# A change to a kernel

A Trainium2 kernel in raw Bass for eight cores. Each change is traced through the code before it is run; then its result is given, and at the end why.

## The inputs

From the reference program:

~~~python
D_MODEL = 2048
BATCH = 32
SEQ = 256
DEPTH = 2
DEC_BATCH = 2
DEC_SEQ = 1024
GRID_W = 64
D_MIX = D_MODEL
D_A = D_MIX // 2
D_B = D_MIX // 4
D_C = D_MIX - D_A - D_B
LRU_BLOCKS = 8
LRU_BW = D_A // LRU_BLOCKS
LRU_C = 8.0
CONV_A_W = 4
FNET_GROUPS = 4
FNET_GW = D_B // FNET_GROUPS
CONV_C_W = 31
D_IN = 2 * D_A + D_B + 2 * D_C
D_FF = ((8 * D_MODEL + 3 * 256 - 1) // (3 * 256)) * 256
N_MOD = 6
EPS = 1e-6
def setup_inputs(seed: int = 0) -> dict:
    key = jax.random.key(seed)
    ks = jax.random.split(key, 32)
    f32 = jnp.float32
    def nrm(k, shape, scale):
        return jax.random.normal(k, shape, f32) * scale
    a0 = jax.random.uniform(ks[12], (DEPTH, 2, D_A), f32, minval=0.9, maxval=0.999)
    return {
        "x_prompt": nrm(ks[0], (BATCH, SEQ, D_MODEL), 1.0),
        "x_sample": nrm(ks[1], (DEC_BATCH, DEC_SEQ, D_MODEL), 1.0),
        "c": nrm(ks[2], (DEC_BATCH, D_MODEL), 1.0),
        "state_lru": nrm(ks[3], (DEC_BATCH, DEPTH, 2, D_A), 1.0),
        "c_ctx": nrm(ks[4], (D_MODEL,), 1.0),
        "w_mod": nrm(ks[5], (DEPTH, D_MODEL, N_MOD * D_MODEL), 0.5 * D_MODEL ** -0.5),
        "b_mod": nrm(ks[6], (DEPTH, N_MOD * D_MODEL), 0.02),
        "norm_mix": 1.0 + nrm(ks[7], (DEPTH, D_MODEL), 0.02),
        "norm_ffn": 1.0 + nrm(ks[8], (DEPTH, D_MODEL), 0.02),
        "w_in": nrm(ks[9], (DEPTH, D_MODEL, D_IN), D_MODEL ** -0.5),
        "conv_a_w": nrm(ks[10], (DEPTH, CONV_A_W, D_A), CONV_A_W ** -0.5),
        "conv_a_b": nrm(ks[11], (DEPTH, D_A), 0.02),
        "lru_wa": nrm(ks[13], (DEPTH, 2, LRU_BLOCKS, LRU_BW, LRU_BW), LRU_BW ** -0.5),
        "lru_ba": nrm(ks[14], (DEPTH, 2, D_A), 0.02),
        "lru_wx": nrm(ks[15], (DEPTH, 2, LRU_BLOCKS, LRU_BW, LRU_BW), LRU_BW ** -0.5),
        "lru_bx": nrm(ks[16], (DEPTH, 2, D_A), 0.02),
        "lru_lam": jnp.log(a0) - jnp.log1p(-a0),
        "conv_c_w": nrm(ks[17], (DEPTH, CONV_C_W, D_C), CONV_C_W ** -0.5),
        "conv_c_b": nrm(ks[18], (DEPTH, D_C), 0.02),
        "ln_c_g": 1.0 + nrm(ks[19], (DEPTH, D_C), 0.02),
        "ln_c_b": nrm(ks[20], (DEPTH, D_C), 0.02),
        "out_norm": 1.0 + nrm(ks[21], (DEPTH, D_MIX), 0.02),
        "w_out": nrm(ks[22], (DEPTH, D_MIX, D_MODEL), D_MIX ** -0.5),
        "w_gu": nrm(ks[23], (DEPTH, D_MODEL, 2 * D_FF), D_MODEL ** -0.5),
        "w_down": nrm(ks[24], (DEPTH, D_FF, D_MODEL), D_FF ** -0.5),
        "final_norm": 1.0 + nrm(ks[25], (D_MODEL,), 0.02),
    }
~~~

## The kernel

This version passes the check below. Parts that the changes do not touch are left out, as marked.

~~~python
import math
from contextlib import ExitStack
import numpy as np
import concourse.bass as bass
import concourse.mybir as mybir
from concourse.bass_utils import run_bass_kernel_spmd
F32 = mybir.dt.float32
BF16 = mybir.dt.bfloat16
AF = mybir.ActivationFunctionType
ALU = mybir.AluOpType
D = 2048
NT = 1280
SEG = 256
NSEG = 5
L = 2
D_A, D_B, D_C = 1024, 512, 512
D_IN = 3584
D_FF = 5632
NHT = D_FF // 128
EPS = 1e-6
CH = [(0, 512), (512, 512), (1024, 256)]
CHSEG = [(0, 2), (2, 2), (4, 1)]
CJ = [0, 0, 1]
BLK = 4096
XW, MW = 21790, 10240
FTO = [0, 1, 2, 3, 4, 5, 6, 7, 8, 9, 13, 14, 15, 10, 11, 12]
PV_LAYER = [("nm", 16), ("nf", 16), ("caw", 32), ("cab", 8), ("ba", 16), ("bx", 16), ("lam", 16),
            ("ccb", 4), ("lng", 4), ("lnb", 4), ("on", 16), ("bmod", 96)]
PV_OFF = {}
# ... lines 30 to 36 left out
NPV = _o
HEAD = 3
COLS = {"out1": 3072, "inB": 2048, "dgC": 31 * 128}
def mods_after(l, at):
    k = at[0]
    if k == "start":
        return [(0, at[1])]
    if k == "A":
        return [(0, 16 + 2 * at[1] + at[2])] if l == 0 else []
    if k == "C":
        return [(0, 32 + at[1])] if l == 0 else []
    if k == "out1":
        return [(0, 36 + at[1] // 2)] if l == 0 and at[1] % 2 else []
    t = at[1]
    if l:
        return []
    if t < 4:
        return [(0, 40 + 2 * t), (0, 41 + 2 * t)]
    if t < 12:
        return [(1, 2 * (t - 4)), (1, 2 * (t - 4) + 1)]
    return [(1, 16 + t - 12)]
def ffn_nk(q):
    return 8 if q < 5 else 4
def ffn_order(q):
    ts = [q * 8 + tl for tl in range(ffn_nk(q))]
    if q == 0:
        return [(t, c) for c in range(3) for t in ts[:HEAD]] + [(t, c) for t in ts[HEAD:] for c in range(3)]
    return [(t, c) for t in ts for c in range(3)]
FFN_ALL = [tc for q in range(6) for tc in ffn_order(q)]
def plan():
    ev = []
    def use(b, few):
        ev.append((b, True, few))
        ev.append((b, False, few))
    for l in range(L):
        if l == 0:
            for i in range(16):
                for m in mods_after(0, ("start", i)):
                    use(("mod",) + m, False)
        ev.append((("inA", l, 0), True, True))
        for n in range(8):
            ev.append((("inA", l, n), False, True))
            if n < 7:
                ev.append((("inA", l, n + 1), True, True))
            for m in mods_after(l, ("A", n, 0)):
                use(("mod",) + m, True)
            use(("inB", l, n) if n < 4 else ("P", l, n - 4), True)
            for m in mods_after(l, ("A", n, 1)):
                use(("mod",) + m, True)
        for i, b in enumerate([("inC", 0), ("inC", 1), ("dgC", 0), ("inC", 2), ("dgC", 1), ("inC", 3), ("dgC", 2), ("dgC", 3)]):
            use((b[0], l, b[1]), True)
            if i % 2:
                for m in mods_after(l, ("C", i // 2)):
                    use(("mod",) + m, True)
        for q in range(8):
            use(("out1", l, q), True)
            for m in mods_after(l, ("out1", q)):
                use(("mod",) + m, True)
        for flag in (True, False):
            for r in range(2):
                ev.append((("outC", l, r), flag, True))
        for q in range(6):
            for t, c in ffn_order(q):
                if c == 0:
                    ev.append((("gu", l, t), True, False))
                if c == 2:
                    ev.append((("gu", l, t), False, False))
                    for m in mods_after(l, ("F", t)):
                        use(("mod",) + m, False)
            if q < 5:
                for r in range(4):
                    use(("down", l, q, r), False)
        for flag in (True, False):
            for r in range(2):
                ev.append((("down5", l, r), flag, False))
    return ev
def slots(ev):
    ends = {b: i for i, (b, begins, few) in enumerate(ev) if not begins}
    free = [-1] * 5
    out = {}
    for i, (b, begins, few) in enumerate(ev):
        if begins:
            s = min(range(3 if few else 5), key=lambda j: (free[j], j))
            assert free[s] < i
            free[s] = ends[b]
            out[b] = s
    return out
def ffn_of(b):
    if b[0] == "mod":
        return 0 if b[1] or b[2] >= 40 else None
    return b[1] if b[0] in ("gu", "down", "down5") else None
class Sig:
    def __init__(self, sem, counts):
        self.sem, self.counts, self.n, self.known = sem, counts, 0, bool(counts)
    def inc(self, *key, by=1):
        self.n += by
        self.counts[key] = self.n
        return self.sem, by
    def at(self, *key):
        return self.sem, self.counts[key] if self.known else self.counts.get(key, 1)
SIGNALS = [
    "pv", "cv", "h0", "mk", "dsm", "id", "post", *("xin%d" % i for i in range(16)), *("w%d" % i for i in range(5)),
    "lw0", "lw1", "yout", "xst",
    "init", "scv", "mod", "modv", "amod", "lrup", "lrupd", "scth", "xpos",
    "sq", "cs", "rsq", "rec", "dgr", "bc", "rst", "nmt", "hb", "hbv",
    "xa", "xpad", "ph", "conv", "xcb", "gate", "th", "ex", "as2", "sqr", "ya", "gel", "u", "fix", "scan", "st",
    "hsum", "mA",
    "inb", "xbt", "y", "ycp", "p1", "mB",
    "incv", "tg", "glu", "vph", "cc", "vc", "vcb", "vs", "lnm", "lnq", "lnv", "ln", "mC",
# ... lines 146 to 148 left out
class Signals:
    def __init__(self, nc, es, counts):
        self.of = {n: Sig(es.enter_context(nc.semaphore("s_" + n)), counts.setdefault(n, {})) for n in SIGNALS}
    def __getitem__(self, n):
        return self.of[n]
def build_once(counts):
# ... lines 155 to 161 left out
    dr["xT"] = nc.dram_tensor("xT", [128, 16, NT], F32, kind="ExternalInput").ap()
    dr["post"] = nc.dram_tensor("post", [128, 640], F32, kind="ExternalInput").ap()
    dr["cv"] = nc.dram_tensor("cv", [128, 32], F32, kind="ExternalInput").ap()
    dr["h0"] = nc.dram_tensor("h0", [128, L * 2 * 8 * NSEG], F32, kind="ExternalInput").ap()
    dr["mask"] = nc.dram_tensor("mask", [128, 4], F32, kind="ExternalInput").ap()
    dr["pv"] = nc.dram_tensor("pv", [128, NPV], F32, kind="ExternalInput").ap()
    dr["ws"] = nc.dram_tensor("ws", [nmain, 128, BLK], F32, kind="ExternalInput").ap()
    dr["pstr"] = nc.dram_tensor("pstr", [4, 128, BLK], F32, kind="ExternalInput").ap()
    dr["id"] = nc.dram_tensor("id", [128, 128], F32, kind="ExternalInput").ap()
    dr["dsm"] = nc.dram_tensor("dsm", [128, 1280], F32, kind="ExternalInput").ap()
    dr["lruw"] = nc.dram_tensor("lruw", [L * 8, 128, 512], F32, kind="ExternalInput").ap()
    dr["yT"] = nc.dram_tensor("yT", [128, 16, NT], F32, kind="ExternalOutput").ap()
    dr["st"] = nc.dram_tensor("st", [128, L * 2 * 8 * NSEG], F32, kind="ExternalOutput").ap()
    dr["xs"] = nc.dram_tensor("xs", [128, 16, NT], F32).ap()
    with ExitStack() as es:
        def sb(name, shape, dt):
            return es.enter_context(nc.sbuf_tensor("sb_" + name, shape, dt))
# ... lines 179 to 201 left out
        ps = es.enter_context(nc.psum_tensor("ps", [128, 8, 512], F32))
        S = Signals(nc, es, counts)
        block = es.enter_context(nc.Block())
        def f32(reg, off, *shape):
            ap = reg[:, off:off + int(np.prod(shape))]
            return ap.rearrange("p (a b) -> p a b", a=shape[0], b=shape[1]) if len(shape) == 2 else ap
        def b16(reg, off, *shape):
            n = int(np.prod(shape))
            ap = reg[:, off:off + n // 2].bitcast(BF16)[:, 0:n]
            if len(shape) == 2:
                ap = ap.rearrange("p (a b) -> p a b", a=shape[0], b=shape[1])
            if len(shape) == 3:
                ap = ap.rearrange("p (a b c) -> p a b c", a=shape[0], b=shape[1], c=shape[2])
            return ap
# ... lines 216 to 235 left out
        mA, mB, mC = b16(mr, 0, 8, NT), b16(mr, 5120, 4, NT), b16(mr, 7680, 4, NT)
        MG = {"A": mA, "B": mB, "C": mC}
        GROUPS = {"A": (8, 0), "B": (4, 8), "C": (4, 12)}
# ... lines 239 to 242 left out
        def pvc(name, l, col):
            return pv[:, PV_OFF[(name, l)] + col:PV_OFF[(name, l)] + col + 1]
        def pvs(name, l, n):
            return pv[:, PV_OFF[(name, l)]:PV_OFF[(name, l)] + n]
        def modc(l, i, kt, j):
            return modv[:, l, i * 16 + kt, j:j + 1]
        def wblk(b, k):
            s, n = slot_of[b], COLS.get(b[0], BLK)
            ap = wr[:, s, 0:n] if s < 3 else b16(mr, 6144 + 2048 * (s - 3), BLK)[:, 0:n]
            return ap.rearrange("p (k n) -> p k n", k=k, n=n // k)
        def landed(b):
            return S["w%d" % slot_of[b]].at(*b)
# ... lines 255 to 279 left out
        def _(sp):
# ... lines 281 to 287 left out
            for l in range(L):
                src = dr["xT"] if l == 0 else dr["xs"]
                sp.wait_ge(*S["mA"].at(l, 7))
                if l:
                    sp.wait_ge(*S["xst"].at(15, 2))
# ... lines 293 to 340 left out
        def _(pe):
            RINGS = {"main": [0, 1, 2], "gate": [3, 4, 5, 6], "four": [0, 1, 2, 3], "b4": [4], "b5": [5], "b6": [6],
                     "seven": [0, 1, 2, 3, 4, 5, 6]}
            def take(ring, key, release):
                i = ring_at.get(ring, 0)
                ring_at[ring] = i + 1
                bk = RINGS[ring][i % len(RINGS[ring])]
                if owner[bk] is not None:
                    pe.wait_ge(*owner[bk])
                owner[bk] = release
                bank_of[key] = bk
                return bk
            def group(bank, W, pairs, col=0):
                out = ps[:, bank, col:col + W]
                for i, (lt, rh) in enumerate(pairs):
                    ins = pe.matmul(out, lt, rh, start=(i == 0), stop=(i == len(pairs) - 1))
                return ins
            def dense(bank, W, t0, bv, col, rhs, nk):
                return group(bank, W, [(bv[:, kt, col:col + 128], rhs[:, kt, t0:t0 + W]) for kt in range(nk)])
            def mods(l, *at):
                for ml, b in mods_after(l, at):
                    bv = wblk(("mod", ml, b), 16)
                    pe.wait_ge(*landed(("mod", ml, b)))
                    if (ml, b) == (0, 16):
                        pe.wait_ge(*S["modv"].at(0, 0, 1))
                    if (ml, b) == (0, 32):
                        pe.wait_ge(*S["modv"].at(0, 2, 1))
                    if (ml, b) == (0, 40):
                        pe.wait_ge(*S["modv"].at(0, 1, 1))
                    if (ml, b) == (1, 0):
                        pe.wait_ge(*S["modv"].at(0, 3, 1))
                    for tl in range(2):
                        ft = 2 * b + tl
                        group(7, 2, [(bv[:, kt, tl * 128:(tl + 1) * 128], scv[:, kt * 2:kt * 2 + 2])
                                     for kt in range(16)], col=2 * ft).then_inc(*S["mod"].inc(ml, ft))
            def tok_sums(bk, col, src, first, last):
                nb = src.shape[1] // 128
                for i in range(nb):
                    ins = pe.matmul(ps[:, bk, col + 2 * i:col + 2 * i + 2], src[:, i * 128:(i + 1) * 128], ones[:, 0:2],
                                    start=first and i == 0, stop=last and i == nb - 1)
                return ins
            def norm_sums(tag, c, i):
                W = CH[c][1]
                if i == 0:
                    last = ("nm", "nf").index(tag[0]) if tag[0] != "fn" else None
                    take(("b4", "b5", "b6")[c], (tag, c),
                         S["fin"].at(15, c) if last is None else S["nmt"].at(tag[1], last, c, 15))
                pe.wait_ge(*S["sq"].at(tag, i, c))
                tok_sums(bank_of[(tag, c)], 0, sqb[:, (3 * i + c if tag == ("nm", 0) else i) % 2, 0:W], i == 0, i == 15).then_inc(*S["cs"].inc(tag, i, c))
            def spread(tag, c, bk):
                W = CH[c][1]
                pe.wait_ge(*S["dgr"].at(tag, c))
                pe.matmul(ps[:, bk, 0:W], onesf[:], dg[:, 0:W], start=True, stop=True).then_inc(*S["bc"].inc(tag, c))
            def norm_spread(tag, c):
                spread(tag, c, bank_of[(tag, c)])
            def group_spread(tag, c):
                spread(tag, c, take("b6", ("bc", tag, c), S["rst"].at(tag, c)))
            def group_sums(l, g, i):
                tag, nt = (g, l), GROUPS[g][0]
                if i == 0:
                    take("b4" if g == "B" else "b5", tag, S["rsq"].at(tag))
                pe.wait_ge(*S["sq"].at(tag, i))
                tok_sums(bank_of[tag], 0, sq2[:, i % 2, :], i == 0, i == nt - 1).then_inc(*S["cs"].inc(tag, i))
            def ln_sums(l, j, c):
                t0, W = CH[c]
                if j == 0 and c == 0:
                    take("b4", ("ln", l), S["lnv"].at(l))
                bk = bank_of[("ln", l)]
                pe.wait_ge(*S["vcb"].at(l, j, c))
                tok_sums(bk, t0 // 64, sqb[:, 0, 0:W], j == 0 and c == 0, False)
                pe.wait_ge(*S["sq"].at(("L", l), j, c))
                tok_sums(bk, 20 + t0 // 64, sqb[:, 1, 0:W], False, j == 3 and c == 2).then_inc(*S["vs"].inc(l, j, c))
            def c_sums(l, j, c):
                t0, W = CH[c]
                tag = ("C", l)
                if j == 0 and c == 0:
                    take("b5", tag, S["rsq"].at(tag))
                pe.wait_ge(*S["sq"].at(tag, j, c))
                tok_sums(bank_of[tag], t0 // 64, sqb[:, (3 * j + c) % 2, 0:W], j == 0 and c == 0,
                         j == 3 and c == 2).then_inc(*S["cs"].inc(tag, j, c))
            def xa(l, n, c):
                b = ("inA", l, n)
                t0, W = CH[c]
                if c == 0:
                    pe.wait_ge(*landed(b))
                if n == 0:
                    pe.wait_ge(*S["hb"].at(l, 0, c, 15))
                    if l == 0:
                        pe.wait_ge(*S["hbv"].at(c, 9))
                bk = take("main", ("xa", l, n, c), S["xpad"].at(l, n, c))
                dense(bk, W, t0, wblk(b, 16), 0, hb, 16).then_inc(*S["xa"].inc(l, n, c))
            def gates(l, n, p):
                lw = lruwb[:, n % 2, :].rearrange("p (g j) -> p g j", g=4, j=128)
                d, c = p // 3, p % 3
                t0, W = CH[c]
                if p == 0:
                    pe.wait_ge(*S["lw%d" % (n % 2)].at(l, n))
                    pe.wait_ge(*S["xcb"].at(l, n))
                for g in range(2):
                    bk = take("gate", ("gate", l, n, p, g), S["th"].at(l, n, p, g))
                    group(bk, W, [(lw[:, 2 * g + d, :], xcb[:, t0:t0 + W])]).then_inc(*S["gate"].inc(l, n, p, g))
            def ya(l, n, c):
                t0, W = CH[c]
                bk = take("main" if n else "gate", ("ya", l, n, c), S["gel"].at(l, n, c))
                dense(bk, W, t0, wblk(("inA", l, n), 16), 128, hb, 16).then_inc(*S["ya"].inc(l, n, c))
            def y_dft(l, tile, parts):
                for s in parts:
                    for st in (2 * s, 2 * s + 1):
                        if st in (0, 4, 8):
                            pe.wait_ge(*S["xbt"].at(l, tile, st // 4))
                        if st % 2 == 0:
                            bk = take("gate", ("y", l, tile, s), S["ycp"].at(l, tile, s))
                        ins = group(bk, 256, [(xbT[:, tile % 2, st * 128:(st + 1) * 128], ccsc)], col=256 * (st % 2))
                    ins.then_inc(*S["y"].inc(l, tile, s))
            def in_b(l, tile, c):
                t0, W = CH[c]
                b = ("inB", l, tile)
                if c == 0:
                    pe.wait_ge(*landed(b))
                bk = take("main", ("inb", l, tile, c), S["xbt"].at(l, tile, c))
                dense(bk, W, t0, wblk(b, 16), 0, hb, 16).then_inc(*S["inb"].inc(l, tile, c))
            def p_dft(l, h, tile):
                Y = Ys[tile]
# ... lines 464 to 475 left out
                group(bk, 256, pairs).then_inc(*S["p1"].inc(l, h, tile))
            def fill(l, n):
                for k in range(4):
                    if k == 0 and 1 <= n <= 4:
                        y_dft(l, n - 1, range(4))
                    if n < 4 and k < 3:
                        in_b(l, n, k)
                    if n >= 4:
                        p_dft(l, n - 4, k)
                    if k == 0 and 1 <= n <= 4:
                        y_dft(l, n - 1, [4])
                if n == 7:
                    for k in range(4):
                        p_dft(l, 4, k)
            def stage_ab(l):
                for c in range(3):
                    xa(l, 0, c)
                    ya(l, 0, c)
                for n in range(8):
                    for c in range(3):
                        gates(l, n, 2 * c)
                        gates(l, n, 2 * c + 1)
                        if n:
                            ya(l, n, c)
                        else:
                            xa(l, 1, c)
                    for c in range(3):
                        if 0 < n < 7:
                            xa(l, n + 1, c)
                    mods(l, "A", n, 0)
                    fill(l, n)
                    mods(l, "A", n, 1)
            def in_c(l, j):
                b = ("inC", l, j)
                bv = wblk(b, 16)
                pe.wait_ge(*landed(b))
                for c, (t0, W) in enumerate(CH):
                    for h in range(2):
                        release = S["tg"].at(l, j, c) if h else S["glu"].at(l, j, c)
                        bk = take("four", ("incv", l, j, c, h), release)
                        dense(bk, W, t0, bv, 128 * h, hb, 16).then_inc(*S["incv"].inc(l, j, c, h))
                        k = 2 * c + h
                        if j == 2 and 1 <= k <= 4:
                            group_sums(l, "B", k - 1)
                        if j == 3 and k != 4:
                            group_sums(l, "A", k + 3 - (k == 5))
            def conv_c(l, j):
# ... lines 523 to 539 left out
            def stage_c(l):
                in_c(l, 0)
                in_c(l, 1)
                mods(l, "C", 0)
                conv_c(l, 0)
                in_c(l, 2)
# ... lines 546 to 578 left out
            def tail_pass(l, kind, rhs, tag):
# ... lines 580 to 582 left out
                for c, (t0, W) in enumerate(CH):
                    for ft in range(16):
# ... lines 585 to 590 left out
                        if c or ft >= 3:
                            k = 16 * c + ft - 3
                            norm_sums(tag, k // 16, k % 16)
                        if c and ft == 9:
                            norm_spread(tag, c - 1)
                for i in range(13, 16):
                    norm_sums(tag, 2, i)
                norm_spread(tag, 2)
            def ffn(l):
                for q in range(6):
                    nk = ffn_nk(q)
                    for t, c in ffn_order(q):
                        t0, W = CH[c]
                        b = ("gu", l, t)
                        bv = wblk(b, 16)
                        if c == 0:
                            pe.wait_ge(*landed(b))
                        if t == 0:
                            pe.wait_ge(*S["hb"].at(l, 1, c, 15))
                        for h in range(2):
                            release = S["actb"].at(l, t, c) if h else S["sil"].at(l, t, c)
                            bk = take("seven", ("gu", l, t, c, h), release)
                            dense(bk, W, t0, bv, 128 * h, hb, 16).then_inc(*S["gu"].inc(l, t, c, h))
                        if c == 2:
                            mods(l, "F", t)
                    if q == 5:
                        return
                    for i in range(48):
                        r, fl, c = i // 12, i // 3 % 4, i % 3
                        t0, W = CH[c]
                        b = ("down", l, q, r)
                        if i % 12 == 0:
                            pe.wait_ge(*landed(b))
                        if i < 3:
                            pe.wait_ge(*S["actb"].at(l, q * 8 + nk - 1, c))
                        bk = take("seven", ("dn", l, q, i), S["xup"].at(l, ("F", q), i))
                        dense(bk, W, t0, wblk(b, 8), 128 * fl, actb, nk).then_inc(*S["dn"].inc(l, q, i))
            pe.wait_ge(*S["init"].at())
            pe.wait_ge(*S["scv"].at(2))
            for i in range(16):
                for c in range(3):
                    norm_sums(("nm", 0), c, i)
                if i % 2:
                    mods(0, "start", i // 2)
            for c in range(3):
                norm_spread(("nm", 0), c)
            for i in range(8, 16):
                mods(0, "start", i)
            for l in range(L):
                stage_ab(l)
# ... lines 641 to 646 left out
        def _(act):
            def square(tag, i, c, k, src):
                W = CH[c][1]
                act.activation(out=sqb[:, k % 2, 0:W], in_=src, func=AF.Square, scale=1.0).then_inc(*S["sq"].inc(tag, i, c))
            def norm_square(tag, c, i):
                t0, W = CH[c]
                if c or i >= 2:
                    pk = 16 * c + i - 2
                    act.wait_ge(*S["cs"].at(tag, pk % 16, pk // 16))
                square(tag, i, c, i, x[:, i, t0:t0 + W])
            def root(tag, c, n):
                if c is None:
                    nb, key = 10, tag
                    act.wait_ge(*(S["cs"].at(tag, n - 1, 2) if tag[0] == "C" else S["cs"].at(tag, n - 1)))
                else:
                    nb, key = CH[c][1] // 128, (tag, c)
                    act.wait_ge(*S["cs"].at(tag, n - 1, c))
                act.activation(out=rt[:, c or 0, 0:nb], in_=ps[:, bank_of[key], 0:2 * nb:2], func=AF.Sqrt,
                               scale=1.0 / (n * 128),
                               bias=cst[:, 0:1]).then_inc(*(S["rsq"].inc(tag) if c is None else S["rsq"].inc(tag, c)))
            def spread_out(tag, c, to):
                t0, W = CH[c]
                act.wait_ge(*S["bc"].at(tag, c))
                act.activation(out=to[:, t0:t0 + W], in_=ps[:, bank_of[("bc", tag, c)], 0:W], func=AF.Copy,
                               scale=1.0).then_inc(*S["rst"].inc(tag, c))
            def shift(l, which, c):
                si = 0 if which == 0 else 3
                t0, W = CH[c]
                act.wait_ge(*S["modv"].at(l, which, 1))
                for kt in range(16):
                    act.wait_ge(*S["nmt"].at(l, which, c, kt))
                    act.activation(out=hb[:, kt, t0:t0 + W], in_=tmps[kt % 4][:, 0:W], func=AF.Identity, scale=1.0,
                                   bias=modc(l, si, kt, CJ[c])).then_inc(*S["hb"].inc(l, which, c, kt))
            def lru_params(l):
                act.activation(out=lrup[:, l, 2, :], in_=pvs("lam", l, 16), func=AF.Exp,
                               scale=-1.0).then_inc(*S["lrup"].inc(l, 0))
                act.wait_ge(*S["lrup"].at(l, 0))
                act.activation(out=lrup[:, l, 2, :], in_=lrup[:, l, 2, :], func=AF.Ln, scale=1.0,
                               bias=cst[:, 1:2]).then_inc(*S["lrup"].inc(l, 1))
            def xpad_in(l, n, c):
                t0, W = CH[c]
                g0, ng = CHSEG[c]
                act.wait_ge(*S["xa"].at(l, n, c))
                act.activation(out=xpads[n % 2][:, g0:g0 + ng, 2:258],
                               in_=ps[:, bank_of[("xa", l, n, c)], 0:W].rearrange("p (a b) -> p a b", a=ng, b=SEG),
                               func=AF.Copy, scale=1.0).then_inc(*S["xpad"].inc(l, n, c))
            def xcb_in(l, n):
                act.wait_ge(*S["conv"].at(l, n, 3))
                act.activation(out=xcb, in_=xcs[n % 2], func=AF.Copy, scale=1.0).then_inc(*S["xcb"].inc(l, n))
            def tanhs(l, n, p):
                d, c = p // 3, p % 3
                t0, W = CH[c]
                for g, to in enumerate((aset[n % 2][d], uset[n % 2][d])):
                    act.wait_ge(*S["gate"].at(l, n, p, g))
                    act.activation(out=to[:, t0:t0 + W], in_=ps[:, bank_of[("gate", l, n, p, g)], 0:W], func=AF.Tanh,
                                   scale=0.5, bias=lrup[:, l, g, d * 8 + n:d * 8 + n + 1]).then_inc(
                                       *S["th"].inc(l, n, p, g))
            def gelu(l, n, c):
                t0, W = CH[c]
                act.wait_ge(*S["ya"].at(l, n, c))
                act.activation(out=Gs[n % 2][:, t0:t0 + W], in_=ps[:, bank_of[("ya", l, n, c)], 0:W],
                               func=AF.Gelu_apprx_tanh, scale=1.0).then_inc(*S["gel"].inc(l, n, c))
            def exp_a(l, n, d):
                a = aset[n % 2][d]
                act.wait_ge(*S["th"].at(l, n, 3 * d + 2, 1))
                act.activation(out=a, in_=a, func=AF.Exp, scale=lrup[:, l, 2, d * 8 + n:d * 8 + n + 1],
                               bias=lrup[:, l, 2, d * 8 + n:d * 8 + n + 1]).then_inc(*S["ex"].inc(l, n, d))
            def square_a(l, n, d):
                act.wait_ge(*S["ex"].at(l, n, d))
                if l or n:
                    pn = 8 * l + n - 1
                    act.wait_ge(*S["u"].at(pn // 8, pn % 8, d, 0))
                act.activation(out=sr[d], in_=aset[n % 2][d], func=AF.Square, scale=1.0).then_inc(*S["as2"].inc(l, n, d))
            def root_a(l, n, d):
                act.wait_ge(*S["as2"].at(l, n, d))
                act.activation(out=sr[d], in_=sr[d], func=AF.Sqrt, scale=-1.0,
                               bias=cst[:, 1:2]).then_inc(*S["sqr"].inc(l, n, d))
            def stage_ab(l):
                act.wait_ge(*S["lrupd"].at(l, 4))
                act.wait_ge(*S["hb"].at(l, 0, 2, 15))
                if l:
                    act.wait_ge(*S["xst"].at(15, 2))
                for c in range(3):
                    xpad_in(l, 0, c)
                for c in range(3):
                    gelu(l, 0, c)
                xcb_in(l, 0)
                for n in range(8):
                    for p in range(4):
                        tanhs(l, n, p)
                    if n:
                        gelu(l, n, 0)
                    tanhs(l, n, 4)
                    tanhs(l, n, 5)
                    if n:
                        gelu(l, n, 1)
                        gelu(l, n, 2)
                    exp_a(l, n, 0)
                    exp_a(l, n, 1)
                    square_a(l, n, 0)
                    square_a(l, n, 1)
                    if n < 7:
                        if n:
                            act.wait_ge(*S["mA"].at(l, n - 1))
                        for c in range(3):
                            xpad_in(l, n + 1, c)
                    root_a(l, n, 0)
                    root_a(l, n, 1)
                    if 1 <= n <= 4:
                        for s in range(5):
                            act.wait_ge(*S["y"].at(l, n - 1, s))
                            act.activation(out=Ys[n - 1][:, 2 * s:2 * s + 2, :],
                                           in_=ps[:, bank_of[("y", l, n - 1, s)], 0:512].rearrange(
# ... lines 760 to 763 left out
            def glu_gate(l, j, c):
                t0, W = CH[c]
                act.wait_ge(*S["incv"].at(l, j, c, 1))
                if j:
                    act.wait_ge(*S["glu"].at(l, j - 1, c))
                act.activation(out=T1[:, t0:t0 + W], in_=ps[:, bank_of[("incv", l, j, c, 1)], 0:W], func=AF.Tanh,
                               scale=0.5).then_inc(*S["tg"].inc(l, j, c))
            def conv_out(l, j, c):
                t0, W = CH[c]
                act.wait_ge(*S["cc"].at(l, j, c))
                act.activation(out=vcs[j][:, t0:t0 + W], in_=ps[:, bank_of[("cc", l, j, c)], 0:W], func=AF.Identity,
                               scale=0.5, bias=pvc("ccb", l, j)).then_inc(*S["vc"].inc(l, j, c))
            def group_square(l, g, i):
                tag = (g, l)
                if i >= 2:
                    act.wait_ge(*S["cs"].at(tag, i - 2))
                elif g == "A":
                    act.wait_ge(*S["cs"].at(("B", l), i + 2))
                if g == "A":
                    act.wait_ge(*S["mA"].at(l, i))
                act.activation(out=sq2[:, i % 2, :], in_=MG[g][:, i, :], func=AF.Square,
                               scale=1.0).then_inc(*S["sq"].inc(tag, i))
            def stage_c(l):
                for c in range(3):
                    glu_gate(l, 0, c)
                for c in range(3):
                    glu_gate(l, 1, c)
                act.wait_ge(*S["mA"].at(l, 7))
                for c in range(3):
                    conv_out(l, 0, c)
# ... lines 794 to 828 left out
            def ln_parts(l, j, c):
                t0, W = CH[c]
                act.wait_ge(*S["vc"].at(l, j, c))
                if j or c:
                    act.wait_ge(*S["vs"].at(l, (3 * j + c - 1) // 3, (3 * j + c - 1) % 3))
                act.activation(out=sqb[:, 0, 0:W], in_=vcs[j][:, t0:t0 + W], func=AF.Copy,
                               scale=1.0).then_inc(*S["vcb"].inc(l, j, c))
                square(("L", l), j, c, 1, vcs[j][:, t0:t0 + W])
            def stage_out(l):
# ... lines 838 to 859 left out
                for c in range(3):
                    spread_out(("C", l), c, rstd)
            def tail_pass(l, kind, tag, to):
                for c in range(3):
                    for i in range(16):
                        act.wait_ge(*S["xup"].at(l, kind, c, i))
                        norm_square(tag, c, i)
                    root(tag, c, 16)
                for c in range(3):
                    if to is not None:
                        shift(*to, c)
            def ffn(l):
                act.wait_ge(*S["hb"].at(l, 1, 2, 15))
                for k, (t, c) in enumerate(FFN_ALL):
                    t0, W = CH[c]
                    act.wait_ge(*S["gu"].at(l, t, c, 0))
                    if k >= 2:
                        act.wait_ge(*S["actb"].at(l, *FFN_ALL[k - 2]))
                    act.activation(out=th[:, k % 2, 0:W], in_=ps[:, bank_of[("gu", l, t, c, 0)], 0:W],
                                   func=AF.Silu, scale=1.0).then_inc(*S["sil"].inc(l, t, c))
# ... lines 880 to 911 left out
        def _(dve):
            spreads = None
            def recip(tag, c):
                nb = 10 if c is None else CH[c][1] // 128
                r = rt[:, 3 if tag[0] == "lrs" else (c or 0), 0:nb]
                key = (tag,) if c is None else (tag, c)
                dve.wait_ge(*S["rsq"].at(*key))
                dve.reciprocal(out=r, in_=r).then_inc(*S["rec"].inc(*key))
                dve.wait_ge(*S["rec"].at(*key))
            def diagonal(tag, c, r):
                nonlocal spreads
                nb = CH[c][1] // 128
                if spreads is not None:
                    dve.wait_ge(*spreads)
                spreads = S["bc"].at(tag, c)
                dve.tensor_tensor(out=dg[:, 0:128 * nb].rearrange("p (a b) -> p a b", a=nb, b=128),
                                  in0=ident[:].unsqueeze(1).to_broadcast([128, nb, 128]),
                                  in1=r.unsqueeze(2).to_broadcast([128, nb, 128]),
                                  op=ALU.mult).then_inc(*S["dgr"].inc(tag, c))
            def norm_prep(tag, c):
                recip(tag, c)
                diagonal(tag, c, rt[:, c, 0:CH[c][1] // 128])
            def group_prep(tag, c, row=0):
                diagonal(tag, c, rt[:, row, CH[c][0] // 128:(CH[c][0] + CH[c][1]) // 128])
            def mod_final(l, part):
                pm = ps[:, 7, 0:192].rearrange("p (f j) -> p f j", f=96, j=2)
                f0, f1 = {0: (0, 32), 2: (32, 48), 1: (48, 80), 3: (80, 96)}[part]
                dve.wait_ge(*S["mod"].at(l, {0: 31, 2: 63, 1: 79, 3: 95}[part] if l == 0 else 95))
                for j in range(2):
                    dve.tensor_tensor(out=modv[:, l, f0:f1, j], in0=pm[:, f0:f1, j],
                                      in1=pv[:, PV_OFF[("bmod", l)] + f0:PV_OFF[("bmod", l)] + f1],
                                      op=ALU.add).then_inc(*S["modv"].inc(l, part, j))
                if part >= 2:
                    return
                gname, si = (("nm", 1), ("nf", 4))[part]
                dve.wait_ge(*S["modv"].at(l, part, 1))
                for j in range(2):
                    dve.scalar_tensor_tensor(out=Amod[:, l, part, :, j], in0=modv[:, l, si * 16:(si + 1) * 16, j],
                                             scalar=1.0, in1=pvs(gname, l, 16), op0=ALU.add,
                                             op1=ALU.mult).then_inc(*S["amod"].inc(l, part, j))
            def lru_params(l):
                dve.tensor_scalar(out=lrup[:, l, 0, :], in0=pvs("ba", l, 16), scalar1=0.5, scalar2=None,
                                  op0=ALU.mult).then_inc(*S["lrupd"].inc(l, 2))
                dve.tensor_scalar(out=lrup[:, l, 1, :], in0=pvs("bx", l, 16), scalar1=0.5, scalar2=None,
                                  op0=ALU.mult).then_inc(*S["lrupd"].inc(l, 3))
                dve.wait_ge(*S["lrup"].at(l, 1))
                dve.tensor_scalar(out=lrup[:, l, 2, :], in0=lrup[:, l, 2, :], scalar1=-4.0, scalar2=None,
                                  op0=ALU.mult).then_inc(*S["lrupd"].inc(l, 4))
            def add_pos(kt, at):
                xv = x[:, kt, 0:1024].rearrange("p (a b) -> p a b", a=16, b=64)
                if kt < 8:
                    tb = post[:, kt * 16:kt * 16 + 16].unsqueeze(2).to_broadcast([128, 16, 64])
                else:
                    tb = post[:, 128 + (kt - 8) * 64:192 + (kt - 8) * 64].unsqueeze(1).to_broadcast([128, 16, 64])
                dve.wait_ge(*S["xin%d" % kt].at(at))
                dve.tensor_tensor(out=xv, in0=xv, in1=tb, op=ALU.add).then_inc(*S["xpos"].inc(at, kt))
            def norm(l, which, c):
                tag = (("nm", "nf")[which], l)
                t0, W = CH[c]
                dve.wait_ge(*S["amod"].at(l, which, 1))
                dve.wait_ge(*S["bc"].at(tag, c))
                for kt in range(16):
                    k = 16 * c + kt
                    if k >= 4:
                        dve.wait_ge(*S["hb"].at(l, which, (k - 4) // 16, (k - 4) % 16))
                    dve.scalar_tensor_tensor(out=tmps[kt % 4][:, 0:W], in0=x[:, kt, t0:t0 + W],
                                             scalar=Amod[:, l, which, kt, CJ[c]:CJ[c] + 1],
                                             in1=ps[:, bank_of[(tag, c)], 0:W],
                                             op0=ALU.mult, op1=ALU.mult).then_inc(*S["nmt"].inc(l, which, c, kt))
                    if c == 0 and kt == 3:
                        norm_prep(tag, 2)
            def scale_group(l, g, i):
                nt, g0 = GROUPS[g]
                dve.wait_ge(*S["rst"].at((g, l), 2))
                dve.scalar_tensor_tensor(out=MG[g][:, i, :], in0=MG[g][:, i, :], scalar=pvc("on", l, g0 + i),
                                         in1=rstd[:, :], op0=ALU.mult, op1=ALU.mult).then_inc(*S["msc"].inc(l, g, i))
            def update(bank, gate, l, ft, c, key):
                t0, W = CH[c]
                dve.scalar_tensor_tensor(out=x[:, ft, t0:t0 + W], in0=ps[:, bank, 0:W], scalar=modc(l, gate, ft, CJ[c]),
                                         in1=x[:, ft, t0:t0 + W], op0=ALU.mult, op1=ALU.add).then_inc(*S["xup"].inc(l, *key))
# ... lines 992 to 1038 left out
            def out_a(l, n):
                u, v = uset[n % 2]
                dve.wait_ge(*S["st"].at(l, n, 1))
                dve.tensor_tensor(out=u, in0=u, in1=v, op=ALU.add).then_inc(*S["hsum"].inc(l, n))
                dve.wait_ge(*S["hsum"].at(l, n))
                dve.wait_ge(*S["gel"].at(l, n, 2))
                dve.tensor_tensor(out=mA[:, n, :], in0=u, in1=Gs[n % 2], op=ALU.mult).then_inc(*S["mA"].inc(l, n))
            def fill(l, n):
                if n < 4:
                    for c, (t0, W) in enumerate(CH):
                        dve.wait_ge(*S["inb"].at(l, n, c))
                        dve.tensor_copy(out=xbT[:, n % 2, t0:t0 + W],
                                        in_=ps[:, bank_of[("inb", l, n, c)], 0:W]).then_inc(*S["xbt"].inc(l, n, c))
                for h in ([n - 4] if n >= 4 else []) + ([4] if n == 7 else []):
                    for tile in range(4):
                        dve.wait_ge(*S["p1"].at(l, h, tile))
                        dve.tensor_copy(out=mB[:, tile, 256 * h:256 * (h + 1)],
                                        in_=ps[:, bank_of[("p1", l, h, tile)], 0:256]).then_inc(*S["mB"].inc(l, h, tile))
            def stage_ab(l):
                conv(l, 0)
                for n in range(8):
                    if n < 7:
                        conv(l, n + 1)
                    fill(l, n)
                    lru(l, n, 0)
                    lru(l, n, 1)
                    out_a(l, n)
# ... lines 1066 to 1117 left out
            def ln_apply(l, j, h):
                if h == 0:
                    dve.wait_ge(*S["rst"].at(("mean", l), 2))
                    dve.tensor_tensor(out=vcs[j], in0=vcs[j], in1=mean, op=ALU.subtract).then_inc(*S["ln"].inc(l, j, 0))
                else:
                    dve.wait_ge(*S["ln"].at(l, j, 0))
                    dve.wait_ge(*S["rst"].at(("lrs", l), 2))
                    dve.tensor_tensor(out=vcs[j], in0=vcs[j], in1=rstd[:, :], op=ALU.mult).then_inc(*S["ln"].inc(l, j, 1))
# ... lines 1126 to 1151 left out
                    if 42 <= i <= 45:
                        scale_group(l, "C", i - 42)
            def tail_pass(l, kind, gate, tag, to):
                for c in range(3):
                    for ft in range(16):
                        dve.wait_ge(*S["tp"].at(l, kind, c, ft))
                        update(bank_of[("tp", l, kind, c, ft)], gate, l, ft, c, (kind, c, ft))
                        if c and ft == 5:
                            norm_prep(tag, c - 1)
                for c in range(3):
                    after(c, to)
            def after(c, to):
                if to is not None:
                    norm(*to, c)
                    return
                t0, W = CH[c]
                dve.wait_ge(*S["bc"].at(("fn", 0), c))
                for kt in range(16):
                    dve.scalar_tensor_tensor(out=x[:, kt, t0:t0 + W], in0=x[:, kt, t0:t0 + W], scalar=pvc("fn", 0, kt),
                                             in1=ps[:, bank_of[(("fn", 0), c)], 0:W], op0=ALU.mult,
                                             op1=ALU.mult).then_inc(*S["fin"].inc(kt, c))
                    if c == 0 and kt == 3:
                        norm_prep(("fn", 0), 2)
            def ffn(l):
                for q in range(6):
                    for t, c in ffn_order(q):
                        t0, W = CH[c]
                        if l == 0 and t == 4 and c == 0:
                            mod_final(0, 3)
                        dve.wait_ge(*S["sil"].at(l, t, c))
                        dve.wait_ge(*S["gu"].at(l, t, c, 1))
                        if q and t % 8 == 0 and c == 0:
                            dve.wait_ge(*S["dn"].at(l, q - 1, 47))
                        dve.tensor_tensor(out=actb[:, t % 8, t0:t0 + W], in0=th[:, FFN_ALL.index((t, c)) % 2, 0:W],
                                          in1=ps[:, bank_of[("gu", l, t, c, 1)], 0:W],
                                          op=ALU.mult).then_inc(*S["actb"].inc(l, t, c))
                    if q == 5:
                        if l == 0:
                            for part in range(4):
                                mod_final(1, part)
                        return
                    if q == 0:
                        dve.wait_ge(*S["modv"].at(l, 3, 1))
                    for i in range(48):
                        ft, c = i // 3, i % 3
                        dve.wait_ge(*S["dn"].at(l, q, i))
                        update(bank_of[("dn", l, q, i)], 5, l, ft, c, (("F", q), i))
            dve.memset(cst[:, 0:1], EPS)
            dve.memset(cst[:, 1:2], 1.0)
            dve.memset(cst[:, 2:3], 0.0)
            dve.memset(stout[:], 0.0)
            dve.memset(onesf[:], 1.0)
# ... lines 1204 to 1222 left out
            for c, (t0, W) in enumerate(CH):
                dve.wait_ge(*S["bc"].at(("nm", 0), c))
                for kt in range(16):
                    dve.tensor_tensor(out=x[:, kt, t0:t0 + W], in0=x[:, kt, t0:t0 + W],
                                      in1=ps[:, bank_of[(("nm", 0), c)], 0:W],
                                      op=ALU.mult).then_inc(*S["nmt"].inc(0, 0, c, kt))
            mod_final(0, 0)
            dve.wait_ge(*S["amod"].at(0, 0, 1))
            dve.wait_ge(*S["nmt"].at(0, 0, 2, 9))
# ... lines 1232 to 1246 left out
def build_program():
    counts = {}
    build_once(counts)
    return build_once(counts)
def _fm(v, ntile):
    return np.ascontiguousarray(np.asarray(v, np.float32).reshape(ntile, 128).T)
def _pos_embed():
    t = np.arange(1024)
    r = (t // 64).astype(np.float32)
    col = (t % 64).astype(np.float32)
    nf = D // 4
    omega = (1.0 / (np.float32(10000.0) ** (np.arange(nf, dtype=np.float32) / np.float32(nf)))).astype(np.float32)
    def enc(p):
        ang = (p[:, None] * omega[None, :]).astype(np.float32)
        return np.concatenate([np.sin(ang), np.cos(ang)], axis=-1)
    return np.concatenate([enc(r), enc(col)], axis=-1).astype(np.float32)
def _pos_table():
    pe = _pos_embed().reshape(16, 64, 16, 128)
    by_row = pe[:, 0, 0:8, :].transpose(2, 1, 0).reshape(128, 128)
    by_col = pe[0, :, 8:16, :].transpose(2, 1, 0).reshape(128, 512)
    return np.ascontiguousarray(np.concatenate([by_row, by_col], axis=1))
def _kblock(w, kt):
    ncols = w.shape[1]
    return w.reshape(kt, 128, ncols).transpose(1, 0, 2).reshape(128, kt * ncols)
def _dft_mats():
    def cs(n):
        k = np.arange(n, dtype=np.float64)
        ang = 2.0 * np.pi * np.outer(k, k) / n
        return np.cos(ang), np.sin(ang)
# ... lines 1276 to 1287 left out
    def pblocks(pc, pns):
        out = np.zeros((4, 128, BLK), np.float32)
        for q in range(4):
            out[q, :, 0:2048] = _kblock(pc[:, q * 256:(q + 1) * 256], 8)
            out[q, :, 2048:4096] = _kblock(pns[:, q * 256:(q + 1) * 256], 8)
        return out
# ... lines 1294 to 1299 left out
_CACHE = {}
def prepare_inputs(x_prompt, x_sample, c, state_lru, c_ctx, w_mod, b_mod, norm_mix, norm_ffn, w_in,
# ... lines 1302 to 1314 left out
    def put(name, l, arr):
        o = PV_OFF[(name, l)]
        pv[:, o:o + arr.shape[1]] = arr
# ... lines 1318 to 1385 left out
    for core in range(8):
        if core < 2:
            X = np.concatenate([x_sample[core], x_prompt[core]], axis=0)
            cv0 = c[core]
        else:
            X = np.concatenate([x_prompt[2 + 5 * (core - 2) + i] for i in range(5)], axis=0)
# ... lines 1392 to 1407 left out
def kernel(**inputs):
    f32 = np.float32
    in_maps = prepare_inputs(**inputs)
    if "nc" not in _CACHE:
        _CACHE["nc"] = build_program()
    nc = _CACHE["nc"]
    res = run_bass_kernel_spmd(nc, in_maps, core_ids=list(range(8)))
    return assemble(res.results)
def assemble(results):
# ... lines 1417 to 1420 left out
    for core in range(8):
        r = results[core]
        Y = np.asarray(r["yT"], f32).transpose(2, 1, 0).reshape(NT, D)
# ... lines 1424 to 1436 left out
~~~

## The check

Each version is built for the chip and then run in the instruction-level simulator with its race detector on. The run must end, and the outputs must be finite and agree with the reference within bounds. A version can fail by a data race, a semaphore race, a deadlock, NaN or inf, wrong values, a read of memory that it has not written, or a refusal by the build. The simulator fills memory that was never written with NaN and refuses most reads of bytes that still belong to an earlier tile.

## Change 1, to the kernel above

~~~diff
--- before.py
+++ after.py
@@ -47,14 +47,13 @@
         return [(0, 32 + at[1])] if l == 0 else []
     if k == "out1":
         return [(0, 36 + at[1] // 2)] if l == 0 and at[1] % 2 else []
-    t = at[1]
     if l:
         return []
-    if t < 4:
-        return [(0, 40 + 2 * t), (0, 41 + 2 * t)]
-    if t < 12:
-        return [(1, 2 * (t - 4)), (1, 2 * (t - 4) + 1)]
-    return [(1, 16 + t - 12)]
+    if k == "F":
+        t = at[1]
+        return [(0, 40 + t)] if t < 8 else [(1, t - 8)]
+    q, r = at[1:]
+    return [(1, 36 + 3 * q + r - 1)] if 1 <= r and 3 * q + r <= 12 else []
 def ffn_nk(q):
     return 8 if q < 5 else 4
 def ffn_order(q):
@@ -106,6 +105,8 @@
             if q < 5:
                 for r in range(4):
                     use(("down", l, q, r), False)
+                    for m in mods_after(l, ("D", q, r)):
+                        use(("mod",) + m, False)
         for flag in (True, False):
             for r in range(2):
                 ev.append((("down5", l, r), flag, False))
@@ -367,7 +368,7 @@
                         pe.wait_ge(*S["modv"].at(0, 2, 1))
                     if (ml, b) == (0, 40):
                         pe.wait_ge(*S["modv"].at(0, 1, 1))
-                    if (ml, b) == (1, 0):
+                    if (ml, b) == (1, 36):
                         pe.wait_ge(*S["modv"].at(0, 3, 1))
                     for tl in range(2):
                         ft = 2 * b + tl
@@ -492,18 +493,23 @@
                     xa(l, 0, c)
                     ya(l, 0, c)
                 for n in range(8):
+                    if n == 0:
+                        for c in range(3):
+                            xa(l, 1, c)
+                        mods(l, "A", n, 0)
                     for c in range(3):
                         gates(l, n, 2 * c)
                         gates(l, n, 2 * c + 1)
                         if n:
                             ya(l, n, c)
                         else:
-                            xa(l, 1, c)
-                    for c in range(3):
-                        if 0 < n < 7:
-                            xa(l, n + 1, c)
-                    mods(l, "A", n, 0)
-                    fill(l, n)
+                            in_b(l, 0, c)
+                    if n:
+                        for c in range(3):
+                            if n < 7:
+                                xa(l, n + 1, c)
+                        mods(l, "A", n, 0)
+                        fill(l, n)
                     mods(l, "A", n, 1)
             def in_c(l, j):
                 b = ("inC", l, j)
@@ -625,6 +631,8 @@
                             pe.wait_ge(*S["actb"].at(l, q * 8 + nk - 1, c))
                         bk = take("seven", ("dn", l, q, i), S["xup"].at(l, ("F", q), i))
                         dense(bk, W, t0, wblk(b, 8), 128 * fl, actb, nk).then_inc(*S["dn"].inc(l, q, i))
+                        if i % 12 == 11:
+                            mods(l, "D", q, r)
             pe.wait_ge(*S["init"].at())
             pe.wait_ge(*S["scv"].at(2))
             for i in range(16):
@@ -731,6 +739,8 @@
                 for c in range(3):
                     gelu(l, 0, c)
                 xcb_in(l, 0)
+                for c in range(3):
+                    xpad_in(l, 1, c)
                 for n in range(8):
                     for p in range(4):
                         tanhs(l, n, p)
@@ -745,9 +755,8 @@
                     exp_a(l, n, 1)
                     square_a(l, n, 0)
                     square_a(l, n, 1)
-                    if n < 7:
-                        if n:
-                            act.wait_ge(*S["mA"].at(l, n - 1))
+                    if 0 < n < 7:
+                        act.wait_ge(*S["mA"].at(l, n - 1))
                         for c in range(3):
                             xpad_in(l, n + 1, c)
                     root_a(l, n, 0)
@@ -936,7 +945,7 @@
             def mod_final(l, part):
                 pm = ps[:, 7, 0:192].rearrange("p (f j) -> p f j", f=96, j=2)
                 f0, f1 = {0: (0, 32), 2: (32, 48), 1: (48, 80), 3: (80, 96)}[part]
-                dve.wait_ge(*S["mod"].at(l, {0: 31, 2: 63, 1: 79, 3: 95}[part] if l == 0 else 95))
+                dve.wait_ge(*S["mod"].at(l, {0: 31, 2: 63, 1: 79, 3: 95}[part] if l == 0 else 71))
                 for j in range(2):
                     dve.tensor_tensor(out=modv[:, l, f0:f1, j], in0=pm[:, f0:f1, j],
                                       in1=pv[:, PV_OFF[("bmod", l)] + f0:PV_OFF[("bmod", l)] + f1],
@@ -1158,26 +1167,26 @@
                         update(bank_of[("tp", l, kind, c, ft)], gate, l, ft, c, (kind, c, ft))
                         if c and ft == 5:
                             norm_prep(tag, c - 1)
-                for c in range(3):
-                    after(c, to)
-            def after(c, to):
-                if to is not None:
-                    norm(*to, c)
-                    return
+                    if c and to is None:
+                        final(c - 1)
+                if to is None:
+                    final(2)
+                else:
+                    for c in range(3):
+                        norm(*to, c)
+            def final(c):
                 t0, W = CH[c]
                 dve.wait_ge(*S["bc"].at(("fn", 0), c))
                 for kt in range(16):
                     dve.scalar_tensor_tensor(out=x[:, kt, t0:t0 + W], in0=x[:, kt, t0:t0 + W], scalar=pvc("fn", 0, kt),
                                              in1=ps[:, bank_of[(("fn", 0), c)], 0:W], op0=ALU.mult,
                                              op1=ALU.mult).then_inc(*S["fin"].inc(kt, c))
-                    if c == 0 and kt == 3:
+                    if c == 1 and kt == 3:
                         norm_prep(("fn", 0), 2)
             def ffn(l):
                 for q in range(6):
                     for t, c in ffn_order(q):
                         t0, W = CH[c]
-                        if l == 0 and t == 4 and c == 0:
-                            mod_final(0, 3)
                         dve.wait_ge(*S["sil"].at(l, t, c))
                         dve.wait_ge(*S["gu"].at(l, t, c, 1))
                         if q and t % 8 == 0 and c == 0:
@@ -1191,6 +1200,8 @@
                                 mod_final(1, part)
                         return
                     if q == 0:
+                        if l == 0:
+                            mod_final(0, 3)
                         dve.wait_ge(*S["modv"].at(l, 3, 1))
                     for i in range(48):
                         ft, c = i // 3, i % 3
~~~

### Trace

1. The diff, hunk by hunk.
   - `mods_after`: "F" now gives one modulation block per `t`, and a new "D" key gives blocks after down blocks.
   - `plan`: adds `use` events for the "D" blocks.
   - PE `mods`: the guard on `modv(0,3,1)` moves from block (1,0) to (1,36) (bank 7).
   - PE `stage_ab`: at n = 0, `xa(l,1,c)` and `mods(l,"A",0,0)` come before the gates, and `in_b(l,0,c)` sits between them (banks 0-2).
   - PE `ffn`: `mods(l,"D",q,r)` at `i % 12 == 11`.
   - ACT `stage_ab`: `xpad_in(l,1,c)` moves before the n loop (`xpads[1]`).
   - DVE `mod_final`: the layer 1 wait goes from key 95 to 71.
   - DVE `tail_pass`: `after` is split into `norm` and `final`, and `final(c-1)` runs inside the c loop.
   - DVE `ffn`: `mod_final(0,3)` moves to after the q = 0 `actb` loop.

2. Are all 96 modulation blocks still produced, each once? Layer 0: start 0-15, A 16-31, C 32-35, out1 36-39, F t = 0..7 gives 40-47. Layer 1: F t = 8..43 gives 0-35. D gives `36 + 3q + r - 1`: q=0, r=1..3 gives 36, 37, 38; q=1 gives 39-41; q=2 gives 42-44; q=3 gives 45-47; q=4 has 3q+r at least 13 and gives none; r=0 gives none. That is 48 and 48.

3. Is key (1,71) the last `mod` increment of layer 1? PE order is F 0-7, D 36-38, F 8-15 (blocks 0-7), D 39-41, F 16-23 (blocks 8-15), D 42-44, F 24-31, D 45-47, F 32-39 (blocks 24-31), F 40-43 (blocks 32-35). The last is block 35, with fts 70 and 71. The semaphore is cumulative and matmuls complete in program order, so the wait covers 36-47 as well. Key 95 would now be mid-way, so the change of constant is needed and right.

4. Does a layer 1 block overwrite bank 7 while DVE reads layer 0? The first layer 1 block in PE order is (1,36), after `down` r=1 of q=0, i = 23. The guard `(ml, b) == (1, 36)` waits `modv(0,3,1)`, whose increment hangs on the second add that reads bank 7. Later layer 1 blocks follow on the same queue. Blocks 40-47 come after the `modv(0,1,1)` guard at block 40, and no DVE read of bank 7 starts before `mod(0,95)`. Each group's `start=True` clears only bits, after the previous group has finished, so earlier columns keep their data.

5. Can the guard deadlock? DVE runs all 24 `actb` products of q=0, then `mod_final(0, 3)`, which waits `mod(0,95)`. PE raises that in `mods(0,"F",7)`, before any `down`. DVE then raises `modv(0,3,1)` and begins its updates. PE at i = 23 needs `xup` through i = 16 for its seven banks, and DVE is already in that loop. The `update` gate columns 80-95 are read after `dve.wait_ge(*S["modv"].at(l, 3, 1))`. No cycle.

6. Does the weight plan match PE order? For q=0: gu 0-2 are opened, c=2 closes gu 0, then mod 40 is used, and so on. Three live blocks plus one mod fit five slots. For `down`, plan has `use(down r)` then `use(mod)`, and PE does i = 12r..12r+11 and then `mods`. At n = 0 of stage A, plan closes inA0, opens inA1, uses mod 16, inB0, mod 17; PE now does `ya(0)`, `xa(1)`, mod 16, `in_b(0)`, mod 17. Every block PE needs is begun in the order it is used. `ffn_of` gives 0 for all layer 1 mods and for 40 up, and all of those still sit in layer 0's ffn. `consumed` and the load loop are partly left out, but their keys and order are unchanged in kind.

7. Slots 3 and 4 lie in `mr`. Could a layer 1 write of `mB` overlap a late mod read? DVE writes `mB` after its own `mod_final(1, ...)`, which waits the last mod, and after its `dn` and `tp` waits. Closed on DVE's queue.

8. PE/ACT at n = 0: is there a cycle? In layer 0 `xa(0,c)` takes banks 0, 1, 2; `ya(0,c)` takes 3, 4, 5. `xa(1,c)` takes 0, 1, 2 after `xpad(l,0,c)`, which ACT does first. ACT then does gelu(0), `xcb_in(0)` (needs `conv(l,0,3)`, which rests on `xpad(0)`), then `xpad_in(1,c)` (needs `xa(1,c)`, already issued ahead of the gates). `gates(0,0)` waits `xcb(l,0)`. `in_b(0,c)` takes banks 0, 1, 2 after `xpad(l,1,c)`, which ACT does before any tanh. DVE does conv(0), conv(1), then `fill(0)` waiting `inb(0,c)`. Each arrow points backward. At n = 1, `ya(1,c)` reuses 0-2 after `xbt(0,c)`, also behind conv(1). `fill(l,0)` contained only the three `in_b` calls, so nothing is lost.

9. Is the earlier write of `xpads[1]` safe? It previously preceded conv(1), which DVE runs right after conv(0), before `lru(0)`. Now it follows `xcb_in(0)`, hence conv(0), hence all DVE work on the layer's norm. For l = 1, `xpads[1]`'s last reader was conv(0,7), far back on DVE's queue and behind `hb(1,0,2,15)`, which ACT waits. The removed site had no `mA` wait at n = 0, so no wait is lost. The region layout and `conv` are left out; the printed order leaves no reader of those bytes between the new and old positions except conv(1). `xpad` increments keep the order 0, 1, 2, ...

10. `final(0)` in the tail: after the c=1 updates DVE waits `bc(fn,0)`. PE raises it at c=1, ft=9, after `norm_prep(fn,0)` at DVE's c=1, ft=5. At PE's (1,9) `norm_sums` takes k=22, i=6 and needs only `xup(1,6)`. Then c=2: `norm_prep(fn,1)` at ft=5 needs `cs(15,1)`, k=31, at PE's c=2, ft=2. `final(1)` waits `bc(fn,1)` from c=2, ft=9, and at kt=3 runs `norm_prep(fn,2)`, whose sums i=13..15 PE issues after its loop with every `xup` done. `final(2)` waits `bc(fn,2)`. `diagonal` waits the prior spread before rewriting `dg`. No cycle, and each prep happens once.

11. Does `final(0)` overwrite `x` columns 0-511 that others still read? `bc(fn,0)` follows `rsq`, which follows every c=0 square; `xup` precedes those, so the read after DVE's own update is ordered too. Later squares and updates touch other columns. It reads bank 4 while PE writes `tp` banks. The `take` for `tp` is left out, but a ring containing 4 would have waited on `fin(15,0)`, which before the change came after all `tp`, so the passing version excludes it. Sums for c=1 and c=2 are in banks 5 and 6. `fin` increments keep c order.

12. Weighing: no fault was reached. The riskiest new access is the layer 1 write of bank 7 beside `mod_final(0,3)`, closed by `if (ml, b) == (1, 36)` with its `modv(0,3,1)` wait. Left-out loads and region layout are the remaining risk. A pass is forecast.

Verdict before the run: it passes the check (chance of passing: 89 in 100).

### Result

The version passed the check. It also gave the right result on a Trainium2 chip.

## Why change 1 passed

A near version failed with a data race:

~~~text
PsumBankConflict: PSUM bank conflict (core 0): DVE READ(ps) and the earlier PE WRITE(ps) both use PSUM bank 7, partitions 0-31, and nothing orders them: the earlier instruction is PE instruction #12689 and engine DVE is only synchronized with PE instructions through #12657.
Prior Instruction I-14896 :  PE Matmult out=[dt.float32@ps_set+3726:[[4096, 128], [1, 2]]] in=[dt.bfloat16@sb_scv_set+30:[[32, 128], [1, 2]], dt.bfloat16@sb_wr_set+12160:[[12288, 128], [1, 128]]] start_tensor_calc=False stop_tensor_calc=True tile_size=(128, 128) tile_position=(0, 0)  update:S[s_mod]++1
[cut]
~~~

From that version to this one:

~~~diff
--- before.py
+++ after.py
@@ -369,5 +369,5 @@
                     if (ml, b) == (0, 40):
                         pe.wait_ge(*S["modv"].at(0, 1, 1))
-                    if (ml, b) == (1, 0):
+                    if (ml, b) == (1, 36):
                         pe.wait_ge(*S["modv"].at(0, 3, 1))
                     for tl in range(2):
@@ -946,5 +946,5 @@
                 pm = ps[:, 7, 0:192].rearrange("p (f j) -> p f j", f=96, j=2)
                 f0, f1 = {0: (0, 32), 2: (32, 48), 1: (48, 80), 3: (80, 96)}[part]
-                dve.wait_ge(*S["mod"].at(l, {0: 31, 2: 63, 1: 79, 3: 95}[part] if l == 0 else 95))
+                dve.wait_ge(*S["mod"].at(l, {0: 31, 2: 63, 1: 79, 3: 95}[part] if l == 0 else 71))
                 for j in range(2):
                     dve.tensor_tensor(out=modv[:, l, f0:f1, j], in0=pm[:, f0:f1, j],
~~~

The place most easily broken is bank 7 at the end of layer 0's feed-forward part. Layer 1's modulation blocks no longer finish in numeric order: blocks 36 to 47 come after `down` blocks of q = 0 to 3, and block 35 comes last, in `mods(0,"F",43)`. Counts on `mod` are cumulative, so the last key is (1,71), and `else 71` makes DVE wait for it.

The near version waited for key 95, which block 47 reaches in q = 3. Its message names a PE write at `ps_set+3726`. Bank 7 starts at 7 × 512 = 3584, so this is column 142 = 2 × 71, the group of ft 71. The unordered DVE read is likely the first add of `mod_final(1, 0)`. "Through #12657" is 32 instructions before #12689, likely the last `gu` matmul of t = 43, which DVE awaited for its product; two groups of 16 matmuls follow.

The rule, from the message and from the Trainium skill's PSUM page: two engines on one bank and quadrant need an order, even at different columns. In the kernel before the change, block 47 was layer 1's last, so 95 was right there.

The other differing line, `(1, 36)`, guards the read by `mod_final(0,3)`; the message does not concern it.

The trace in hindsight. The forecast was right, and step 3 decided it. Step 12 calls the guard at block 36 the riskiest place, yet step 5's `xup` waits (i = 23 needs i = 16) already put block 36 behind `modv(0,3,1)`.

False:
- Step 4, "no DVE read of bank 7 starts before `mod(0,95)`": parts 0, 2 and 1 wait for 31, 63 and 79; it holds only after the guard at block 40.
- Step 6, "Three live blocks plus one mod": gu 0 is closed first, so two plus one.
- Step 10, "needs only `xup(1,6)`": the square also waits for `cs` with pk = 20.

Steps 6, 7, 9 and 11 rest partly on left-out lines (loads, `conv`, region layout, tail `take`); the pass settles those doubts for the simulator, and the chip run gave right values.

To carry over. When a change reorders producers that share one cumulative semaphore and one PSUM bank, list their new issue order and check that the reader's wait names the last one issued that no guard holds back until the read is done, not the highest-numbered.
